# A change to a kernel

A Trainium2 kernel in Tile. Each change is traced through the code before it is run; then its result is given, and at the end why.

## The inputs

From the reference program:

~~~python
D_MODEL = 1024
BATCH = 1
SEQ = 1024
DEPTH = 1
CHUNK = 64
SGU_BLOCK = 128
SGU_WIDTH = D_MODEL
SGU_GROUPS = 8
SGU_GROUP_DIM = SGU_WIDTH // SGU_GROUPS
RWKV_HEAD = 64
RWKV_WIDTH = D_MODEL
RWKV_HEADS = RWKV_WIDTH // RWKV_HEAD
DECAY_LORA = max(32, int(round(1.8 * D_MODEL ** 0.5 / 32)) * 32)
ICLR_LORA = max(32, int(round(1.8 * D_MODEL ** 0.5 / 32)) * 32)
GATE_LORA = max(32, int(round(0.6 * D_MODEL ** 0.8 / 32)) * 32)
D_FF = int(round(8 * D_MODEL / 3 / 128)) * 128
CONV_WIDTH = 3
LN_EPS = 1e-5
GN_EPS = 64e-5
ALPHA = (2.0 * DEPTH) ** 0.25
BETA = (8.0 * DEPTH) ** -0.25
SHIFT_W = 3 * RWKV_WIDTH + DECAY_LORA + ICLR_LORA + GATE_LORA
IN_COLS = 2 * SGU_WIDTH + SHIFT_W + 2 * D_MODEL
IN_SPLITS = [SGU_WIDTH, 2 * SGU_WIDTH, 2 * SGU_WIDTH + SHIFT_W]
RWKV_SPLITS = [RWKV_WIDTH, 2 * RWKV_WIDTH, 3 * RWKV_WIDTH, 3 * RWKV_WIDTH + DECAY_LORA,
               3 * RWKV_WIDTH + DECAY_LORA + ICLR_LORA]
_first_inputs = setup_inputs
~~~

The reference program's inputs, by name, type and shape:

~~~text
x: float32 [1, 1024, 1024]
ln_in_g: float32 [1024]
ln_in_b: float32 [1024]
w_in: float32 [1, 1024, 7456]
b_gate: float32 [1, 2048]
mu_shift: float32 [1, 3360]
sgu_ln_g: float32 [1, 1024]
sgu_ln_b: float32 [1, 1024]
w_s: float32 [1, 8, 128, 128]
b_s: float32 [1, 8, 128]
w0: float32 [1, 1024]
w2: float32 [1, 64, 1024]
a0: float32 [1, 1024]
a2: float32 [1, 64, 1024]
g2: float32 [1, 160, 1024]
k_k: float32 [1, 1024]
k_a: float32 [1, 1024]
r_k: float32 [1, 16, 64]
lnx_g: float32 [1, 1024]
lnx_b: float32 [1, 1024]
w_o: float32 [1, 1024, 1024]
ln1_g: float32 [1, 1024]
ln1_b: float32 [1, 1024]
w_up: float32 [1, 1024, 5376]
conv_w: float32 [1, 3, 2688]
conv_b: float32 [1, 2688]
w_down: float32 [1, 2688, 1024]
ln2_g: float32 [1, 1024]
ln2_b: float32 [1, 1024]
~~~

## The kernel

This version passes the check below. Parts that the changes do not touch are left out, as marked.

~~~python
from contextlib import ExitStack
import numpy as np
import concourse.bass as bass
from concourse import mybir
from concourse._compat import with_exitstack
from concourse.masks import make_identity
F32 = mybir.dt.float32
F32R = mybir.dt.float32r
AF = mybir.ActivationFunctionType
ALU = mybir.AluOpType
AX = mybir.AxisListType
P = 128
D = 1024
S = 1024
HT = 512
KT = 8
NCH = 8
NPAIR = 8
FF = 2688
NF = FF // P
GRP = 3
ALPHA = 2.0 ** 0.25
LN_EPS = 1e-5
GN_EPS = 64e-5
DECAY_C = float(np.exp(-0.5))
C_W0, C_A0, C_KK, C_KA, C_RK, C_LG, C_LB = (8 * i for i in range(7))
C_BGA, C_BGB, C_MUR, C_MUK, C_MUV = (56 + 8 * i for i in range(5))
C_MUL = 96
C_CW = 99
C_CB = C_CW + 3 * NF
NPAR = C_CB + NF
T_U, T_V, T_R, T_K, T_VAL, T_L, T_GA, T_GB = 0, 8, 16, 24, 32, 40, 43, 51
@with_exitstack
def hybrid_block(ctx: ExitStack, tc, x, w_in, w_loc, pars, rows, bs, ws, w2a2, g2, w_o, w_up, w_dn, out):
    nc = tc.nc
    V, A, G, T = nc.vector, nc.scalar, nc.gpsimd, nc.tensor
    const = ctx.enter_context(tc.tile_pool(name="const", bufs=1))
    dram = ctx.enter_context(tc.tile_pool(name="dram", bufs=1, space=bass.MemoryType.DRAM))
    tiny = ctx.enter_context(tc.tile_pool(name="tiny", bufs=4))
    xl_d = dram.tile([KT, P, D], F32, name="xl_d")
    v_d = dram.tile([KT, P, KT, P], F32, name="v_d")
    m_d = dram.tile([KT, P, S], F32, name="m_d")
    a_d = [dram.tile([64, 1040], F32, name=f"a_d{i}") for i in range(2)]
    y_d = [dram.tile([64, 1040], F32, name=f"y_d{i}") for i in range(2)]
    x_d = [dram.tile([64, 1040], F32, name=f"x_d{i}") for i in range(2)]
    ident = const.tile([P, P], F32, name="ident")
    make_identity(nc, ident)
    par = const.tile([P, NPAR], F32, name="par")
    nc.sync.dma_start(par, pars)
    omu = const.tile([P, 27], F32, name="omu")
    V.tensor_scalar(omu, par[:, C_MUR:C_MUR + 27], -1.0, 1.0, ALU.mult, ALU.add)
    oka = const.tile([P, 8], F32, name="oka")
    V.tensor_scalar(oka, par[:, C_KA:C_KA + 8], -1.0, 1.0, ALU.mult, ALU.add)
    eps_ln = const.tile([P, 1], F32, name="eps_ln")
    G.memset(eps_ln, LN_EPS)
    eps_gn = const.tile([P, 1], F32, name="eps_gn")
    G.memset(eps_gn, GN_EPS)
    bones = const.tile([P, P], F32, name="bones")
# ... lines 59 to 61 left out
    cm = const.tile([P, P], F32, name="cm")
    V.scalar_tensor_tensor(cm, bones, -1.0 / 64.0, ident, ALU.mult, ALU.add)
    b2 = bones.rearrange("p (h c) -> p h c", h=2)[:, :, 0]
    tri = const.tile([P, P], F32, name="tri")
    G.memset(tri, 1.0)
    for q in range(2):
        rs = slice(64 * q, 64 * q + 64)
        G.affine_select(out=tri[rs, 0:64], in_=tri[rs, 0:64], pattern=[[1, 64]], compare_op=ALU.is_gt,
                        fill=0.0, base=0, channel_multiplier=-1)
        G.affine_select(out=tri[rs, 64:128], in_=tri[rs, 64:128], pattern=[[1, 64]], compare_op=ALU.is_ge,
                        fill=0.0, base=0, channel_multiplier=-1)
    msk1 = const.tile([P, 64], F32, name="msk1")
    msk2 = const.tile([P, 64], F32, name="msk2")
# ... lines 75 to 84 left out
        G.affine_select(out=msk1[o:o + 32, c:c + 16], in_=msk1[o:o + 32, c:c + 16], pattern=[[0, 16]],
                        compare_op=ALU.is_ge, fill=0.0, base=-16, channel_multiplier=1)
    smask = const.tile([P, HT], F32, name="smask")
    G.memset(smask, 1.0)
    G.memset(smask.rearrange("p (c t) -> p c t", t=64)[:, :, 0:1], 0.0)
    def rstd_of(var, eps, scale=1.0, n=1, tag="rs"):
        s = tiny.tile([P, n], F32, name="rs_s", tag=tag + "s")
        A.activation(s, var, AF.Sqrt, bias=eps, scale=scale)
        r = tiny.tile([P, n], F32, name="rs_r", tag=tag + "r")
        V.reciprocal(r, s)
        return r
    def layer_norm(dst, src, g_bc, b_bc):
        st = tiny.tile([P, 2, 6], F32, name="ln_st")
        for q in range(2):
            V.bn_stats(st[:, q, :], src[:, q * HT:(q + 1) * HT])
        mv = tiny.tile([P, 2], F32, name="ln_mv")
        V.bn_aggr(mv, st)
        r = rstd_of(mv[:, 1:2], eps_ln)
        V.tensor_scalar(dst, src, mv[:, 0:1], r, ALU.subtract, ALU.mult)
        V.tensor_tensor(dst, dst, g_bc, ALU.mult)
        G.tensor_tensor(dst, dst, b_bc, ALU.add)
    def split(hi, lo, raw, hi_eng="a", lo_eng="g"):
        if hi_eng == "a":
            A.copy(hi, raw)
        else:
            V.tensor_copy(hi, raw)
        (G if lo_eng == "g" else V).tensor_tensor(lo, raw, hi.bitcast(F32), ALU.subtract)
    def mm3(ps, lh, ll, rh, rl, first, last):
        T.matmul(ps, lh, rh, start=first, stop=False)
        T.matmul(ps, lh, rl, start=False, stop=False)
        T.matmul(ps, ll, rh, start=False, stop=last)
    st_t = ExitStack()
    tpool = st_t.enter_context(tc.tile_pool(name="tpool", bufs=1))
    xh = [tpool.tile([P, KT, HT], F32R, name=f"xh{h}") for h in range(2)]
    xlo = [tpool.tile([P, KT, HT], F32R, name=f"xlo{h}") for h in range(2)]
    with ExitStack() as st:
        ap = st.enter_context(tc.tile_pool(name="ap", bufs=1))
        aw = st.enter_context(tc.tile_pool(name="aw", bufs=3))
        ps_t = st.enter_context(tc.tile_pool(name="ps_ta", bufs=3, space=bass.MemoryType.PSUM))
        ps_v = st.enter_context(tc.tile_pool(name="ps_va", bufs=4, space=bass.MemoryType.PSUM))
        zrow = ap.tile([64, 1040], F32, name="zrow")
# ... lines 126 to 129 left out
        bc = [ap.tile([P, D], F32, name=f"bc{i}") for i in range(4)]
        for i in range(4):
            nc.scalar.dma_start(bc[i], rows[i:i + 1, :].partition_broadcast(P))
        wvh = [ap.tile([P, D], F32R, name=f"wvh{k}") for k in range(KT)]
        wvl = [ap.tile([P, D], F32R, name=f"wvl{k}") for k in range(KT)]
        for n in range(KT):
            h, off = n // 4, (n % 4) * P
            xt = aw.tile([P, D], F32, name="xt")
# ... lines 138 to 140 left out
            for q in range(2):
                pt = ps_t.tile([P, 4, P], F32, name="pt")
# ... lines 143 to 147 left out
        for k in range(KT):
            wr = aw.tile([P, D], F32, name="wvr")
            nc.sync.dma_start(wr, w_loc[k])
            split(wvh[k], wvl[k], wr, lo_eng="v" if k % 2 else "g")
        for n in range(KT):
            h, off = n // 4, (n % 4) * P
            vt = aw.tile([P, D], F32, name="vt")
            for j in range(2):
                pv = ps_v.tile([P, HT], F32, name="pv")
# ... lines 157 to 163 left out
    with ExitStack() as st:
        ep = st.enter_context
        lo_p = ep(tc.tile_pool(name="lora", bufs=1))
        wp = ep(tc.tile_pool(name="wp", bufs=2))
        fp = ep(tc.tile_pool(name="fp", bufs=6))
        b1 = ep(tc.tile_pool(name="b1", bufs=1))
        b2p = ep(tc.tile_pool(name="b2p", bufs=2))
        ivp = ep(tc.tile_pool(name="ivp", bufs=3))
        sm = ep(tc.tile_pool(name="sm", bufs=2))
        ps_m = ep(tc.tile_pool(name="ps_m", bufs=2, space=bass.MemoryType.PSUM))
        ps_p = ep(tc.tile_pool(name="ps_p", bufs=3, space=bass.MemoryType.PSUM))
        ps_c = ep(tc.tile_pool(name="ps_c", bufs=2, space=bass.MemoryType.PSUM))
        ps_y = ep(tc.tile_pool(name="ps_y", bufs=1, space=bass.MemoryType.PSUM))
        def load_w(t):
            wr = wp.tile([P, D], F32, name="wr", bufs=1)
            nc.sync.dma_start(wr, w_in[t])
            wh = wp.tile([P, D], F32R, name="wh")
            wl = wp.tile([P, D], F32R, name="wl")
            split(wh, wl, wr)
            return wh, wl
        def gemm(w, h, m=P):
            ps = ps_m.tile([P, HT], F32, name="ps")
            for k in range(KT):
                mm3(ps[0:m, :], w[0][:, k * P:k * P + m], w[1][:, k * P:k * P + m],
                    xh[h][:, k, :], xlo[h][:, k, :], k == 0, k == KT - 1)
            return ps
        def shifted(dst, ps, prev, mu, om, m=P):
            sh = b2p.tile([P, HT + 1], F32, name="sh")
            if prev is None:
                G.memset(sh[0:m, 0:1], 0.0)
            else:
                G.tensor_copy(sh[0:m, 0:1], prev[0:m, HT:HT + 1])
            A.mul(sh[0:m, 1:HT + 1], ps[0:m, :], mu[0:m])
            V.scalar_tensor_tensor(dst, ps[0:m, :], om[0:m], sh[0:m, 0:HT], ALU.mult, ALU.add)
            return sh
        wa = lo_p.tile([P, S], F32, name="wa")
        gd0 = lo_p.tile([P, S], F32, name="gd0")
        gd1 = lo_p.tile([32, S], F32, name="gd1")
        for i, (dst, m) in enumerate(((wa, P), (gd0, P), (gd1, 32))):
            w = load_w(T_L + i)
            prev = None
            for h in range(2):
                ps = gemm(w, h, m)
                sl = dst[:, h * HT:(h + 1) * HT]
                prev = shifted(sl, ps, prev, par[:, C_MUL + i:C_MUL + i + 1], omu[:, 24 + i:25 + i], m)
                if i == 0:
                    A.activation(sl[0:64], sl[0:64], AF.Tanh)
                else:
                    A.activation(sl, sl, AF.Sigmoid)
        gen = {}
        def stage_g(p):
            for nm, base, mc in (("k", T_K, 1), ("r", T_R, 0), ("v", T_VAL, 2)):
                w = load_w(base + p)
                prev = None
                for h in range(2):
                    ps = gemm(w, h)
                    dst = b2p.tile([P, HT], F32, name="t_" + nm)
                    prev = shifted(dst, ps, prev, par[:, C_MUR + 8 * mc + p:C_MUR + 8 * mc + p + 1],
                                   omu[:, 8 * mc + p:8 * mc + p + 1])
                    gen[nm, p, h] = dst
            l2 = b2p.tile([P, P], F32, name="l2")
            nc.sync.dma_start(l2, w2a2[:, p * P:(p + 1) * P])
            lg = b2p.tile([P, P], F32, name="lg")
            nc.sync.dma_start(lg, g2[0:P, p * P:(p + 1) * P])
            lg1 = b2p.tile([32, P], F32, name="lg1")
            nc.sync.dma_start(lg1, g2[P:160, p * P:(p + 1) * P])
            gen["lw", p] = (l2, lg, lg1)
        def c8(t):
            return t.rearrange("p (c t) -> p c t", t=64)
        HD = (slice(0, 64), slice(64, 128))
        def stage_prep(p, h):
            pc = lambda base: par[:, base + p:base + p + 1]
            l2, lg, lg1 = gen["lw", p]
            hs = slice(h * HT, (h + 1) * HT)
            r, k, v = gen["r", p, h], gen["k", p, h], gen["v", p, h]
            psw = ps_p.tile([P, HT], F32, name="pp")
            T.matmul(psw, l2[0:64, :], wa[0:64, hs], start=True, stop=True)
            sg = fp.tile([P, HT], F32, name="f")
            A.activation(sg, psw, AF.Sigmoid, bias=pc(C_W0))
            psa = ps_p.tile([P, HT], F32, name="pp")
            T.matmul(psa, l2[64:128, :], wa[64:128, hs], start=True, stop=True)
            a = fp.tile([P, HT], F32, name="f")
            A.activation(a, psa, AF.Sigmoid, bias=pc(C_A0))
            cs = fp.tile([P, HT], F32, name="f")
            V.tensor_tensor_scan(cs, smask, sg, 0.0, ALU.mult, ALU.add)
            gam = b2p.tile([P, NCH, 65], F32, name="gam")
            G.memset(gam[:, :, 0:1], 1.0)
            A.activation(gam[:, :, 1:65], c8(cs), AF.Exp, scale=-DECAY_C)
            gin = fp.tile([P, HT], F32, name="f")
            A.activation(gin, cs, AF.Exp, scale=DECAY_C)
            sq = fp.tile([P, HT], F32, name="f")
            A.activation(sq, k, AF.Square, scale=pc(C_KK))
            pk = ps_p.tile([P, HT], F32, name="pp")
            for i in range(4):
                T.matmul(pk[:, 2 * i:2 * i + 2], sq[:, i * P:(i + 1) * P], b2, start=True, stop=True)
            mx = tiny.tile([P, 8], F32, name="mx")
            V.tensor_scalar_max(mx, pk[:, 0:8], 1e-24)
            sr = tiny.tile([P, 8], F32, name="sr")
            A.activation(sr, mx, AF.Sqrt)
            rn = tiny.tile([P, 8], F32, name="rn")
            V.reciprocal(rn, sr)
            prn = ps_p.tile([P, HT], F32, name="pp")
            for i in range(4):
                for hd in range(2):
                    T.matmul(prn[HD[hd], i * P:(i + 1) * P], rn[:, 2 * i + hd:2 * i + hd + 1].to_broadcast([P, 64]),
                             ident, start=True, stop=True)
            kkn = fp.tile([P, HT], F32, name="f")
            V.scalar_tensor_tensor(kkn, k, pc(C_KK), prn, ALU.mult, ALU.mult)
            ar = [b2p.tile([P, NCH, 2, 64], F32, name=f"ar{hd}") for hd in range(2)]
            bk = b1.tile([P, NCH, 2, 64], F32, name="bk")
            t1 = fp.tile([P, HT], F32, name="f")
            V.tensor_tensor(t1, kkn, a, ALU.mult)
            t2 = fp.tile([P, HT], F32, name="f")
            V.tensor_scalar(t2, a, pc(C_KA), oka[:, p:p + 1], ALU.mult, ALU.add)
            kh = fp.tile([P, HT], F32, name="f")
            V.tensor_tensor(kh, t2, k, ALU.mult)
            for hd in range(2):
                rs = HD[hd]
                V.scalar_tensor_tensor(ar[hd][rs, :, 0, :], c8(kkn)[rs], -1.0, gam[rs, :, 0:64], ALU.mult, ALU.mult)
                V.tensor_tensor(ar[hd][rs, :, 1, :], c8(r)[rs], gam[rs, :, 1:65], ALU.mult)
                V.tensor_tensor(bk[rs, :, hd, :], c8(t1)[rs], c8(gin)[rs], ALU.mult)
                V.tensor_tensor(bk[rs, :, 1 - hd, :], c8(kh)[rs], c8(gin)[rs], ALU.mult)
            bo = fp.tile([P, HT], F32, name="f")
            V.scalar_tensor_tensor(bo, r, pc(C_RK), kh, ALU.mult, ALU.mult)
            psb = ps_p.tile([P, HT], F32, name="pp")
            T.matmul(psb, bones, bo, start=True, stop=True)
            bv = b2p.tile([P, HT], F32, name="bv")
            V.tensor_tensor(bv, psb, v, ALU.mult)
            nb = b2p.tile([P, NCH, 2, 64], F32, name="nb")
            for hd in range(2):
                rs = HD[hd]
                ot = HD[1 - hd]
                for q in range(2):
                    pg = ps_p.tile([P, 4, 2, 64], F32, name="pp")
# ... lines 298 to 302 left out
                    V.tensor_tensor(nb[rs, cc, :, :], pg[rs], tb[rs], ALU.mult)
                    V.tensor_tensor(ar[hd][ot, cc, :, :], pg[ot], tb[ot], ALU.mult)
            bkt = b1.tile([P, NCH, P], F32, name="bkt")
            for q in range(2):
                pb = ps_p.tile([P, 4, P], F32, name="pp")
                for c in range(4):
                    T.transpose(pb[:, c, :], bk[:, 4 * q + c, :, :], ident)
                A.copy(bkt[:, 4 * q:4 * q + 4, :], pb)
            sv = [b1.tile([P, NCH, 64], F32, name=f"sv{hd}") for hd in range(2)]
            uv = [b1.tile([P, NCH, 64], F32, name=f"uv{hd}") for hd in range(2)]
            pv = ps_p.tile([P, NCH, 64], F32, name="pp")
# ... lines 314 to 317 left out
            for hd in range(2):
                ot = HD[1 - hd]
                A.copy(sv[hd][ot], pv[ot])
                V.tensor_copy(uv[hd][ot], pv[ot])
            i = h
            av = a_d[i].rearrange("(h c b) e -> h c (b e)", h=2, c=NCH)[:, :, 0:4096]
            for hd in range(2):
                nc.sync.dma_start(av[hd].rearrange("c (s t) -> s c t", t=64), nb[HD[hd], :, 0, :])
            da = b1.tile([64, 16, 16], F32, name="da")
            nc.sync.dma_start(da, a_d[i][:, 0:1024].rearrange("u (s t) -> u s t", t=64)[:, :, 0:16])
            yd = b1.tile([64, 16, 16], F32, name="yd")
            E = V
            E.tensor_copy(yd, da)
            E.memset(yd.rearrange("u s t -> u (s t)")[:, 0:256:17], 1.0)
            for s in range(1, 15):
                n = 15 - s
                tm = b1.tile([64, 64], F32, name="tm", bufs=2)
# ... lines 335 to 338 left out
            xd = b1.tile([64, 16, 16], F32, name="xd")
            E.tensor_copy(xd, yd.rearrange("u s t -> u t s"))
            y1 = ivp.tile([P, NCH, 64], F32, name="iv")
            x1 = ivp.tile([P, NCH, 64], F32, name="iv")
            for src, dd, dst in ((yd, y_d[i], y1), (xd, x_d[i], x1)):
                nc.sync.dma_start(dd[:, 0:1024].rearrange("u (s t) -> u s t", t=64)[:, :, 0:16], src)
                dv = dd.rearrange("(h c b) e -> h c (b e)", h=2, c=NCH)[:, :, 0:4096]
                for hd in range(2):
                    nc.sync.dma_start(dst[HD[hd]], dv[hd].rearrange("c (s t) -> s c t", t=64))
            def prod(lhs, rhs):
                pr = ps_p.tile([P, NCH, 64], F32, name="pp")
                for c in range(NCH):
                    for rs in HD:
                        T.matmul(pr[rs, c, :], lhs[rs, c], rhs[rs, c], start=True, stop=True)
                return pr
            def mb(m):
                return m.unsqueeze(1).to_broadcast([P, NCH, 64])
            a0 = nb[:, :, 0, :]
            r1 = ivp.tile([P, NCH, 64], F32, name="iv")
            V.tensor_tensor(r1, prod(a0, x1), mb(msk1), ALU.mult)
            x2, y2 = x1, y1
            px2 = prod(y1, r1)
            py2 = prod(r1, y1)
            V.tensor_tensor(x2, px2, x1, ALU.add)
            V.tensor_tensor(y2, py2, y1, ALU.add)
            r2 = ivp.tile([P, NCH, 64], F32, name="iv")
            V.tensor_tensor(r2, prod(a0, x2), mb(msk2), ALU.mult)
            y3 = b2p.tile([P, NCH, 64], F32, name="y3")
            V.tensor_tensor(y3, prod(r2, y2), y2, ALU.add)
            gen["u", p, h] = (ar, bkt, sv, uv, nb, y3, gam, bv)
        carry = {}
        def stage_chain(p, h):
            ar, bkt, sv, uv, nb, y3, gam, bv = gen["u", p, h]
# ... lines 372 to 377 left out
            py = ps_y.tile([P, NCH, 64], F32, name="py")
            for c in range(NCH):
                lastc = h == 1 and c == NCH - 1
                px = ps_c.tile([P, 64], F32, name="pc")
                for hd in range(2):
                    T.matmul(px[HD[hd], :], ar[hd][:, c, 0, :], sv[hd][:, c, :], start=True, stop=True)
                xs = sm.tile([P, 64], F32, name="xs")
# ... lines 385 to 387 left out
                if not lastc:
                    sgm = sm.tile([P, 64], F32, name="sgm")
# ... lines 390 to 392 left out
                pu = ps_c.tile([P, 64], F32, name="pc")
                for rs in HD:
                    T.matmul(pu[rs, :], y3[rs, c, :], xs[rs, :], start=True, stop=True)
                V.tensor_copy(uv[0][HD[0], c, :], pu[HD[0], :])
                A.copy(uv[1][HD[1], c, :], pu[HD[1], :])
                if not lastc:
                    pst = ps_c.tile([P, 64], F32, name="pc")
                    for hd in range(2):
                        T.matmul(pst[HD[hd], :], bkt[:, c, HD[hd]], uv[hd][:, c, :], start=True, stop=True)
                    if c == NCH - 1:
                        cr = sm.tile([P, 64], F32, name="cr", bufs=1)
# ... lines 404 to 410 left out
                for hd in range(2):
                    rs = HD[hd]
                    T.matmul(py[rs, c, :], nb[rs, c, 1, :], uv[hd][rs, c, :], start=False, stop=True)
            l2, lg, lg1 = gen["lw", p]
            pc = lambda base: par[:, base + p:base + p + 1]
            hs = slice(h * HT, (h + 1) * HT)
            yq = fp.tile([P, NCH, 64], F32, name="f")
            A.activation(yq, py, AF.Square)
            ssq = tiny.tile([P, NCH], F32, name="ssq")
            V.tensor_reduce(ssq, yq, AX.X, ALU.add)
            rg = rstd_of(ssq, eps_gn, scale=1.0 / 64.0, n=NCH, tag="gn")
            yn = fp.tile([P, NCH, 64], F32, name="f")
            V.tensor_tensor(yn, py, rg.unsqueeze(2).to_broadcast([P, NCH, 64]), ALU.mult)
            pt = ps_p.tile([P, HT], F32, name="pp")
            for c in range(NCH):
                for rs in HD:
                    T.matmul(pt[rs, c * 64:c * 64 + 64], yn[rs, c, :], ident[rs, rs], start=True, stop=True)
            yf = fp.tile([P, HT], F32, name="f")
            A.activation(yf, pt, AF.Identity, bias=pc(C_LB), scale=pc(C_LG))
            G.tensor_tensor(yf, yf, bv, ALU.add)
            psg = ps_p.tile([P, HT], F32, name="pp")
            T.matmul(psg, lg, gd0[:, hs], start=True, stop=False)
            T.matmul(psg, lg1, gd1[:, hs], start=False, stop=True)
            yb = b2p.tile([P, HT], F32, name="yb", bufs=3)
            V.tensor_tensor(yb, yf, psg, ALU.mult)
            gen["yb", p, h] = yb
        def stage_sgu(p):
            wst = b1.tile([P, P], F32, name="wst")
            nc.scalar.dma_start(wst, ws[p])
            bsb = b1.tile([P, P], F32, name="bsb")
            nc.scalar.dma_start(bsb, bs[p:p + 1, :].partition_broadcast(P))
            pw = ps_p.tile([P, P], F32, name="pp")
            T.transpose(pw, wst, ident)
            wsT = b1.tile([P, P], F32, name="wst")
            A.copy(wsT[0:64, :], pw[0:64, :])
            A.copy(wsT[64:128, 64:128], pw[64:128, 64:128])
            G.memset(wsT[64:128, 0:64], 0.0)
            wu = load_w(T_U + p)
            gus = []
            for h in range(2):
                vt = fp.tile([P, 4, P], F32, name="f")
                nc.scalar.dma_start(vt, v_d[p][:, 4 * h:4 * h + 4, :])
                pz = ps_p.tile([P, 4, P], F32, name="pp")
                for n in range(4):
                    T.matmul(pz[:, n, :], vt[:, n, :], wsT, start=True, stop=True)
                zt = fp.tile([P, 4, P], F32, name="f")
                V.tensor_tensor(zt, pz, bsb.unsqueeze(1).to_broadcast([P, 4, P]), ALU.add)
                pu = gemm(wu, h)
                gu = b2p.tile([P, HT], F32, name="gu")
                A.activation(gu, pu, AF.Gelu)
                G.tensor_tensor(gu, gu, zt.rearrange("p n c -> p (n c)"), ALU.mult)
                gus.append(gu)
            wg = load_w(T_GA + p)
            for h in range(2):
                pg = gemm(wg, h)
                ga = fp.tile([P, HT], F32, name="f")
                A.activation(ga, pg, AF.Sigmoid, bias=par[:, C_BGA + p:C_BGA + p + 1])
                V.tensor_tensor(gus[h], gus[h], ga, ALU.mult)
            wb = load_w(T_GB + p)
            for h in range(2):
                pb = gemm(wb, h)
                gb = fp.tile([P, HT], F32, name="f")
                A.activation(gb, pb, AF.Sigmoid, bias=par[:, C_BGB + p:C_BGB + p + 1])
                G.tensor_tensor(gb, gb, gen["yb", p, h], ALU.mult)
                V.tensor_tensor(gus[h], gus[h], gb, ALU.add)
                nc.scalar.dma_start(m_d[p][:, h * HT:(h + 1) * HT], gus[h])
        stage_g(0)
        stage_prep(0, 0)
        for p in range(NPAIR):
            stage_chain(p, 0)
            stage_prep(p, 1)
            if p + 1 < NPAIR:
                stage_g(p + 1)
            if p > 0:
                stage_sgu(p - 1)
            stage_chain(p, 1)
            if p + 1 < NPAIR:
                stage_prep(p + 1, 0)
        stage_sgu(NPAIR - 1)
    st_t.close()
    xp = ctx.enter_context(tc.tile_pool(name="xp", bufs=1))
    x1h = [xp.tile([P, KT, HT], F32R, name=f"x1h{h}") for h in range(2)]
    x1l = [xp.tile([P, KT, HT], F32R, name=f"x1l{h}") for h in range(2)]
    acc = [xp.tile([P, D], F32, name=f"acc{n}") for n in range(KT)]
    with ExitStack() as st:
        ep = st.enter_context
        wo = ep(tc.tile_pool(name="wo", bufs=1))
        ow = ep(tc.tile_pool(name="ow", bufs=2))
        ps_o = ep(tc.tile_pool(name="ps_o", bufs=4, space=bass.MemoryType.PSUM))
        ps_t = ep(tc.tile_pool(name="ps_to", bufs=3, space=bass.MemoryType.PSUM))
        bc = [wo.tile([P, D], F32, name=f"bo{i}") for i in range(2)]
# ... lines 502 to 504 left out
        for k in range(KT):
            wr = ow.tile([P, D], F32, name="wor")
            nc.sync.dma_start(wr, w_o[k * P:(k + 1) * P, :])
            woh.append(wo.tile([P, D], F32R, name=f"woh{k}"))
            wol.append(wo.tile([P, D], F32R, name=f"wol{k}"))
            split(woh[k], wol[k], wr, lo_eng="v" if k % 2 else "g")
        for n in range(KT):
            h, off = n // 4, (n % 4) * P
            mr = ow.tile([P, KT, P], F32, name="wor")
            nc.sync.dma_start(mr, m_d[:, :, n * P:(n + 1) * P].rearrange("k p t -> p k t"))
            mh = ow.tile([P, KT, P], F32R, name="mh")
            ml = ow.tile([P, KT, P], F32R, name="ml")
            split(mh, ml, mr, lo_eng="v")
            nc.scalar.dma_start(acc[n], xl_d[n])
            for j in range(2):
                js = slice(j * HT, (j + 1) * HT)
                po = ps_o.tile([P, HT], F32, name="po")
# ... lines 522 to 525 left out
            for q in range(2):
                pt = ps_t.tile([P, 4, P], F32, name="pt2")
# ... lines 528 to 532 left out
    with ExitStack() as st:
        ep = st.enter_context
        fw = ep(tc.tile_pool(name="fw", bufs=2))
        fs = ep(tc.tile_pool(name="fs", bufs=2))
        hp = ep(tc.tile_pool(name="hp", bufs=GRP + 1))
        ps_u = ep(tc.tile_pool(name="ps_u", bufs=4, space=bass.MemoryType.PSUM))
        ps_d = ep(tc.tile_pool(name="ps_d", bufs=4, space=bass.MemoryType.PSUM))
        b2c = [fs.tile([P, D], F32, name=f"bf{i}", bufs=1) for i in range(2)]
        for i in range(2):
            nc.scalar.dma_start(b2c[i], rows[6 + i:7 + i, :].partition_broadcast(P))
        def load2(src, bufs):
            wr = fw.tile([P, D], F32, name="wr2")
            nc.sync.dma_start(wr, src)
            wh = fw.tile([P, D], F32R, name=f"fh{bufs}", bufs=bufs)
            wl = fw.tile([P, D], F32R, name=f"fl{bufs}", bufs=bufs)
            split(wh, wl, wr)
            return wh, wl
        def up(w, h):
            ps = ps_u.tile([P, HT], F32, name="pu")
            for k in range(KT):
                mm3(ps, w[0][:, k * P:(k + 1) * P], w[1][:, k * P:(k + 1) * P],
                    x1h[h][:, k, :], x1l[h][:, k, :], k == 0, k == KT - 1)
            return ps
        for g in range(NF // GRP):
            hh, hl, wd = [], [], []
            for f in range(g * GRP, (g + 1) * GRP):
                wg = load2(w_up[f], 2)
                wv = load2(w_up[NF + f], 2)
                th = hp.tile([P, S], F32R, name="th")
                tl = hp.tile([P, S], F32R, name="tl")
                gb = fs.tile([P, S + 2], F32, name="gb", bufs=1)
                G.memset(gb[:, 0:2], 0.0)
                cw = lambda i: par[:, C_CW + i * NF + f:C_CW + i * NF + f + 1]
                for h in range(2):
# ... lines 567 to 569 left out
                    t0 = fs.tile([P, HT], F32, name="t0")
# ... lines 571 to 581 left out
            for n in range(KT):
                ns = slice(n * P, (n + 1) * P)
                for j in range(2):
                    js = slice(j * HT, (j + 1) * HT)
                    po = ps_d.tile([P, HT], F32, name="pd")
# ... lines 587 to 592 left out
                if g == NF // GRP - 1:
                    layer_norm(acc[n], acc[n], b2c[0], b2c[1])
                    nc.sync.dma_start(out[n * P:(n + 1) * P, :], acc[n])
def _col_tiles(w):
    k, c = w.shape
    n = (c + P - 1) // P
    if n * P != c:
        w = np.concatenate([w, np.zeros((k, n * P - c), w.dtype)], 1)
    return np.ascontiguousarray(w.reshape(k // P, P, n, P).transpose(2, 1, 0, 3).reshape(n, P, (k // P) * P))
def _cols(v):
    v = np.asarray(v).reshape(-1)
    n = (v.size + P - 1) // P
    v = np.concatenate([v, np.zeros(n * P - v.size, v.dtype)])
    return v.reshape(n, P).T
def _layout(inp):
    g = {k: np.asarray(v) for k, v in inp.items()}
    w_in = g["w_in"][0]
    sh = w_in[:, 2048:5408]
    parts = [w_in[:, 0:1024], w_in[:, 1024:2048], sh[:, 0:1024], sh[:, 1024:2048], sh[:, 2048:3072],
             sh[:, 3072:3360], w_in[:, 5408:6432], w_in[:, 6432:7456]]
    mu = g["mu_shift"][0]
    cw = g["conv_w"][0]
    pars = [g["w0"], g["a0"], g["k_k"], g["k_a"], g["r_k"], g["lnx_g"], g["lnx_b"], g["b_gate"],
            mu, cw[0], cw[1], cw[2], g["conv_b"]]
    rows = [g["ln_in_g"], g["ln_in_b"], g["sgu_ln_g"][0], g["sgu_ln_b"][0], g["ln1_g"][0], g["ln1_b"][0],
            g["ln2_g"][0], g["ln2_b"][0]]
    c = np.ascontiguousarray
    return [
        c(g["x"][0]),
        c(np.concatenate([_col_tiles(c(q)) for q in parts], 0)),
        c(parts[1].reshape(KT, P, D)),
        c(np.concatenate([_cols(q) for q in pars], 1)),
        c(np.stack(rows)),
        c(g["b_s"][0]),
        c(g["w_s"][0]),
        c(np.concatenate([g["w2"][0], g["a2"][0]], 0)),
        c(g["g2"][0]),
        c(g["w_o"][0]),
        _col_tiles(c(g["w_up"][0])),
        c(g["w_down"][0]),
    ]
def kernel(**inputs):
# ... lines 635 to 637 left out
    nc = _bacc.Bacc("TRN2", target_bir_lowering=False, num_devices=1)
    arrays, args = {}, []
    for i, a in enumerate(_layout(inputs)):
        arrays[f"in_{i}_dram"] = a
        args.append(nc.dram_tensor(f"in_{i}_dram", a.shape, mybir.dt.from_np(a.dtype), kind="ExternalInput").ap())
    args.append(nc.dram_tensor("out_0_dram", (S, D), F32, kind="ExternalOutput").ap())
# ... lines 644 to 648 left out
~~~

## The check

Each version is built for the chip and then run in the instruction-level simulator with its race detector on. The run must end, and the outputs must be finite and agree with the reference within bounds. A version can fail by a data race, a semaphore race, a deadlock, NaN or inf, wrong values, a read of memory that it has not written, or a refusal by the build. The simulator fills memory that was never written with NaN and refuses most reads of bytes that still belong to an earlier tile. Tile gives a tile its slot at its first write; tiles of one tag take their slots in the order in which the code first writes them, while other ready work may be reordered; a deadlock over slots is found when the kernel is built.

## Change 1, to the kernel above

~~~diff
--- before.py
+++ after.py
@@ -31,7 +31,7 @@
 NPAR = C_CB + NF
 T_U, T_V, T_R, T_K, T_VAL, T_L, T_GA, T_GB = 0, 8, 16, 24, 32, 40, 43, 51
 @with_exitstack
-def hybrid_block(ctx: ExitStack, tc, x, w_in, w_loc, pars, rows, bs, ws, w2a2, g2, w_o, w_up, w_dn, out):
+def hybrid_block(ctx: ExitStack, tc, x, w_in, w_loc, pars, rows, bs, ws, lor, w_o, w_up, w_dn, out):
     nc = tc.nc
     V, A, G, T = nc.vector, nc.scalar, nc.gpsimd, nc.tensor
     const = ctx.enter_context(tc.tile_pool(name="const", bufs=1))
@@ -84,7 +84,7 @@
         c = o % 64
         G.affine_select(out=msk1[o:o + 32, c:c + 16], in_=msk1[o:o + 32, c:c + 16], pattern=[[0, 16]],
                         compare_op=ALU.is_ge, fill=0.0, base=-16, channel_multiplier=1)
-    smask = const.tile([P, HT], F32, name="smask")
+    smask = const.tile([P, P], F32, name="smask")
     G.memset(smask, 1.0)
     G.memset(smask.rearrange("p (c t) -> p c t", t=64)[:, :, 0:1], 0.0)
     def rstd_of(var, eps, scale=1.0, n=1, tag="rs"):
@@ -165,15 +165,16 @@
         ep = st.enter_context
         lo_p = ep(tc.tile_pool(name="lora", bufs=1))
         wp = ep(tc.tile_pool(name="wp", bufs=2))
-        fp = ep(tc.tile_pool(name="fp", bufs=6))
+        fp = ep(tc.tile_pool(name="fp", bufs=2))
         b1 = ep(tc.tile_pool(name="b1", bufs=1))
         b2p = ep(tc.tile_pool(name="b2p", bufs=2))
-        ivp = ep(tc.tile_pool(name="ivp", bufs=3))
         sm = ep(tc.tile_pool(name="sm", bufs=2))
         ps_m = ep(tc.tile_pool(name="ps_m", bufs=2, space=bass.MemoryType.PSUM))
         ps_p = ep(tc.tile_pool(name="ps_p", bufs=3, space=bass.MemoryType.PSUM))
         ps_c = ep(tc.tile_pool(name="ps_c", bufs=2, space=bass.MemoryType.PSUM))
         ps_y = ep(tc.tile_pool(name="ps_y", bufs=1, space=bass.MemoryType.PSUM))
+        def ftile(tag="f"):
+            return fp.tile([P, HT], F32, name=tag, tag=tag, bufs={"f": 5, "ff": 2, "fs": 2}[tag])
         def load_w(t):
             wr = wp.tile([P, D], F32, name="wr", bufs=1)
             nc.sync.dma_start(wr, w_in[t])
@@ -188,29 +189,40 @@
                     xh[h][:, k, :], xlo[h][:, k, :], k == 0, k == KT - 1)
             return ps
         def shifted(dst, ps, prev, mu, om, m=P):
-            sh = b2p.tile([P, HT + 1], F32, name="sh")
+            sh = b1.tile([P, HT + 1], F32, name="sh")
             if prev is None:
                 G.memset(sh[0:m, 0:1], 0.0)
             else:
-                G.tensor_copy(sh[0:m, 0:1], prev[0:m, HT:HT + 1])
+                G.tensor_copy(sh[0:m, 0:1], prev[0:m, :])
             A.mul(sh[0:m, 1:HT + 1], ps[0:m, :], mu[0:m])
             V.scalar_tensor_tensor(dst, ps[0:m, :], om[0:m], sh[0:m, 0:HT], ALU.mult, ALU.add)
-            return sh
+            if prev is not None:
+                return None
+            cr = tiny.tile([P, 1], F32, name="shc")
+            G.tensor_copy(cr[0:m, :], sh[0:m, HT:HT + 1])
+            return cr
         wa = lo_p.tile([P, S], F32, name="wa")
         gd0 = lo_p.tile([P, S], F32, name="gd0")
-        gd1 = lo_p.tile([32, S], F32, name="gd1")
-        for i, (dst, m) in enumerate(((wa, P), (gd0, P), (gd1, 32))):
+        gd1 = lo_p.tile([P, 256], F32, name="gd1")
+        for i, (dst, m) in enumerate(((wa, P), (gd0, P), (None, 32))):
             w = load_w(T_L + i)
             prev = None
             for h in range(2):
                 ps = gemm(w, h, m)
-                sl = dst[:, h * HT:(h + 1) * HT]
+                sl = ftile()[0:32, :] if dst is None else dst[:, h * HT:(h + 1) * HT]
                 prev = shifted(sl, ps, prev, par[:, C_MUL + i:C_MUL + i + 1], omu[:, 24 + i:25 + i], m)
                 if i == 0:
                     A.activation(sl[0:64], sl[0:64], AF.Tanh)
                 else:
                     A.activation(sl, sl, AF.Sigmoid)
+                if dst is None:
+                    for q in range(2):
+                        o = 32 * (2 * h + q)
+                        nc.scalar.dma_start(gd1[o:o + 32, :], sl[:, 256 * q:256 * q + 256])
         gen = {}
+        HD = (slice(0, 64), slice(64, 128))
+        def c8(t):
+            return t.rearrange("p (c t) -> p c t", t=64)
         def stage_g(p):
             for nm, base, mc in (("k", T_K, 1), ("r", T_R, 0), ("v", T_VAL, 2)):
                 w = load_w(base + p)
@@ -221,37 +233,31 @@
                     prev = shifted(dst, ps, prev, par[:, C_MUR + 8 * mc + p:C_MUR + 8 * mc + p + 1],
                                    omu[:, 8 * mc + p:8 * mc + p + 1])
                     gen[nm, p, h] = dst
-            l2 = b2p.tile([P, P], F32, name="l2")
-            nc.sync.dma_start(l2, w2a2[:, p * P:(p + 1) * P])
-            lg = b2p.tile([P, P], F32, name="lg")
-            nc.sync.dma_start(lg, g2[0:P, p * P:(p + 1) * P])
-            lg1 = b2p.tile([32, P], F32, name="lg1")
-            nc.sync.dma_start(lg1, g2[P:160, p * P:(p + 1) * P])
-            gen["lw", p] = (l2, lg, lg1)
-        def c8(t):
-            return t.rearrange("p (c t) -> p c t", t=64)
-        HD = (slice(0, 64), slice(64, 128))
-        def stage_prep(p, h):
+            lw = b2p.tile([P, 3, P], F32, name="lw")
+            nc.sync.dma_start(lw, lor[p])
+            gen["lw", p] = lw
+        def stage_a(p, h):
             pc = lambda base: par[:, base + p:base + p + 1]
-            l2, lg, lg1 = gen["lw", p]
+            lw = gen["lw", p]
             hs = slice(h * HT, (h + 1) * HT)
             r, k, v = gen["r", p, h], gen["k", p, h], gen["v", p, h]
             psw = ps_p.tile([P, HT], F32, name="pp")
-            T.matmul(psw, l2[0:64, :], wa[0:64, hs], start=True, stop=True)
-            sg = fp.tile([P, HT], F32, name="f")
-            A.activation(sg, psw, AF.Sigmoid, bias=pc(C_W0))
+            T.matmul(psw, lw[0:64, 0, :], wa[0:64, hs], start=True, stop=True)
+            cs = ftile()
+            A.activation(cs, psw, AF.Sigmoid, bias=pc(C_W0))
             psa = ps_p.tile([P, HT], F32, name="pp")
-            T.matmul(psa, l2[64:128, :], wa[64:128, hs], start=True, stop=True)
-            a = fp.tile([P, HT], F32, name="f")
+            T.matmul(psa, lw[64:128, 0, :], wa[64:128, hs], start=True, stop=True)
+            a = ftile()
             A.activation(a, psa, AF.Sigmoid, bias=pc(C_A0))
-            cs = fp.tile([P, HT], F32, name="f")
-            V.tensor_tensor_scan(cs, smask, sg, 0.0, ALU.mult, ALU.add)
+            for i in range(4):
+                ss = slice(i * P, (i + 1) * P)
+                V.tensor_tensor_scan(cs[:, ss], smask, cs[:, ss], 0.0, ALU.mult, ALU.add)
             gam = b2p.tile([P, NCH, 65], F32, name="gam")
             G.memset(gam[:, :, 0:1], 1.0)
             A.activation(gam[:, :, 1:65], c8(cs), AF.Exp, scale=-DECAY_C)
-            gin = fp.tile([P, HT], F32, name="f")
+            gin = ftile()
             A.activation(gin, cs, AF.Exp, scale=DECAY_C)
-            sq = fp.tile([P, HT], F32, name="f")
+            sq = ftile()
             A.activation(sq, k, AF.Square, scale=pc(C_KK))
             pk = ps_p.tile([P, HT], F32, name="pp")
             for i in range(4):
@@ -267,28 +273,21 @@
                 for hd in range(2):
                     T.matmul(prn[HD[hd], i * P:(i + 1) * P], rn[:, 2 * i + hd:2 * i + hd + 1].to_broadcast([P, 64]),
                              ident, start=True, stop=True)
-            kkn = fp.tile([P, HT], F32, name="f")
-            V.scalar_tensor_tensor(kkn, k, pc(C_KK), prn, ALU.mult, ALU.mult)
             ar = [b2p.tile([P, NCH, 2, 64], F32, name=f"ar{hd}") for hd in range(2)]
             bk = b1.tile([P, NCH, 2, 64], F32, name="bk")
-            t1 = fp.tile([P, HT], F32, name="f")
+            kkn = ftile()
+            V.scalar_tensor_tensor(kkn, k, pc(C_KK), prn, ALU.mult, ALU.mult)
+            t1 = ftile()
             V.tensor_tensor(t1, kkn, a, ALU.mult)
-            t2 = fp.tile([P, HT], F32, name="f")
-            V.tensor_scalar(t2, a, pc(C_KA), oka[:, p:p + 1], ALU.mult, ALU.add)
-            kh = fp.tile([P, HT], F32, name="f")
-            V.tensor_tensor(kh, t2, k, ALU.mult)
+            V.tensor_scalar(a, a, pc(C_KA), oka[:, p:p + 1], ALU.mult, ALU.add)
+            V.tensor_tensor(a, a, k, ALU.mult)
+            kh = a
             for hd in range(2):
                 rs = HD[hd]
-                V.scalar_tensor_tensor(ar[hd][rs, :, 0, :], c8(kkn)[rs], -1.0, gam[rs, :, 0:64], ALU.mult, ALU.mult)
-                V.tensor_tensor(ar[hd][rs, :, 1, :], c8(r)[rs], gam[rs, :, 1:65], ALU.mult)
+                G.tensor_tensor(ar[hd][rs, :, 1, :], c8(r)[rs], gam[rs, :, 1:65], ALU.mult)
                 V.tensor_tensor(bk[rs, :, hd, :], c8(t1)[rs], c8(gin)[rs], ALU.mult)
                 V.tensor_tensor(bk[rs, :, 1 - hd, :], c8(kh)[rs], c8(gin)[rs], ALU.mult)
-            bo = fp.tile([P, HT], F32, name="f")
-            V.scalar_tensor_tensor(bo, r, pc(C_RK), kh, ALU.mult, ALU.mult)
-            psb = ps_p.tile([P, HT], F32, name="pp")
-            T.matmul(psb, bones, bo, start=True, stop=True)
-            bv = b2p.tile([P, HT], F32, name="bv")
-            V.tensor_tensor(bv, psb, v, ALU.mult)
+                V.scalar_tensor_tensor(ar[hd][rs, :, 0, :], c8(kkn)[rs], -1.0, gam[rs, :, 0:64], ALU.mult, ALU.mult)
             nb = b2p.tile([P, NCH, 2, 64], F32, name="nb")
             for hd in range(2):
                 rs = HD[hd]
@@ -302,14 +301,18 @@
                     cc = slice(4 * q, 4 * q + 4)
                     V.tensor_tensor(nb[rs, cc, :, :], pg[rs], tb[rs], ALU.mult)
                     V.tensor_tensor(ar[hd][ot, cc, :, :], pg[ot], tb[ot], ALU.mult)
-            bkt = b1.tile([P, NCH, P], F32, name="bkt")
+            i = h
+            av = a_d[i].rearrange("(h c b) e -> h c (b e)", h=2, c=NCH)[:, :, 0:4096]
+            for hd in range(2):
+                nc.sync.dma_start(av[hd].rearrange("c (s t) -> s c t", t=64), nb[HD[hd], :, 0, :])
+            bkt = b2p.tile([P, NCH, P], F32, name="bkt")
             for q in range(2):
                 pb = ps_p.tile([P, 4, P], F32, name="pp")
                 for c in range(4):
                     T.transpose(pb[:, c, :], bk[:, 4 * q + c, :, :], ident)
                 A.copy(bkt[:, 4 * q:4 * q + 4, :], pb)
-            sv = [b1.tile([P, NCH, 64], F32, name=f"sv{hd}") for hd in range(2)]
-            uv = [b1.tile([P, NCH, 64], F32, name=f"uv{hd}") for hd in range(2)]
+            sv = [b2p.tile([P, NCH, 64], F32, name=f"sv{hd}") for hd in range(2)]
+            uv = [b2p.tile([P, NCH, 64], F32, name=f"uv{hd}") for hd in range(2)]
             pv = ps_p.tile([P, NCH, 64], F32, name="pp")
             for c in range(NCH):
                 for hd in range(2):
@@ -319,10 +322,16 @@
                 ot = HD[1 - hd]
                 A.copy(sv[hd][ot], pv[ot])
                 V.tensor_copy(uv[hd][ot], pv[ot])
+            bo = ftile()
+            V.scalar_tensor_tensor(bo, r, pc(C_RK), kh, ALU.mult, ALU.mult)
+            psb = ps_p.tile([P, HT], F32, name="pp")
+            T.matmul(psb, bones, bo, start=True, stop=True)
+            bv = b2p.tile([P, HT], F32, name="bv", bufs=3)
+            V.tensor_tensor(bv, psb, v, ALU.mult)
+            gen["u", p, h] = (ar, bkt, sv, uv, nb, gam, bv)
+        def stage_b(p, h):
+            nb = gen["u", p, h][4]
             i = h
-            av = a_d[i].rearrange("(h c b) e -> h c (b e)", h=2, c=NCH)[:, :, 0:4096]
-            for hd in range(2):
-                nc.sync.dma_start(av[hd].rearrange("c (s t) -> s c t", t=64), nb[HD[hd], :, 0, :])
             da = b1.tile([64, 16, 16], F32, name="da")
             nc.sync.dma_start(da, a_d[i][:, 0:1024].rearrange("u (s t) -> u s t", t=64)[:, :, 0:16])
             yd = b1.tile([64, 16, 16], F32, name="yd")
@@ -338,9 +347,9 @@
                 E.tensor_tensor(yd[:, 0:s, s + 1:16], yd[:, 0:s, s + 1:16], tv, ALU.add)
             xd = b1.tile([64, 16, 16], F32, name="xd")
             E.tensor_copy(xd, yd.rearrange("u s t -> u t s"))
-            y1 = ivp.tile([P, NCH, 64], F32, name="iv")
-            x1 = ivp.tile([P, NCH, 64], F32, name="iv")
-            for src, dd, dst in ((yd, y_d[i], y1), (xd, x_d[i], x1)):
+            y1 = b1.tile([P, NCH, 64], F32, name="iy")
+            x1 = b1.tile([P, NCH, 64], F32, name="ix")
+            for src, dd, dst in ((xd, x_d[i], x1), (yd, y_d[i], y1)):
                 nc.sync.dma_start(dd[:, 0:1024].rearrange("u (s t) -> u s t", t=64)[:, :, 0:16], src)
                 dv = dd.rearrange("(h c b) e -> h c (b e)", h=2, c=NCH)[:, :, 0:4096]
                 for hd in range(2):
@@ -354,21 +363,21 @@
             def mb(m):
                 return m.unsqueeze(1).to_broadcast([P, NCH, 64])
             a0 = nb[:, :, 0, :]
-            r1 = ivp.tile([P, NCH, 64], F32, name="iv")
+            r1 = b1.tile([P, NCH, 64], F32, name="ir")
             V.tensor_tensor(r1, prod(a0, x1), mb(msk1), ALU.mult)
-            x2, y2 = x1, y1
             px2 = prod(y1, r1)
             py2 = prod(r1, y1)
-            V.tensor_tensor(x2, px2, x1, ALU.add)
-            V.tensor_tensor(y2, py2, y1, ALU.add)
-            r2 = ivp.tile([P, NCH, 64], F32, name="iv")
-            V.tensor_tensor(r2, prod(a0, x2), mb(msk2), ALU.mult)
+            V.tensor_tensor(x1, px2, x1, ALU.add)
+            V.tensor_tensor(y1, py2, y1, ALU.add)
+            r2 = b1.tile([P, NCH, 64], F32, name="ir")
+            V.tensor_tensor(r2, prod(a0, x1), mb(msk2), ALU.mult)
             y3 = b2p.tile([P, NCH, 64], F32, name="y3")
-            V.tensor_tensor(y3, prod(r2, y2), y2, ALU.add)
-            gen["u", p, h] = (ar, bkt, sv, uv, nb, y3, gam, bv)
+            V.tensor_tensor(y3, prod(r2, y1), y1, ALU.add)
+            gen["y3", p, h] = y3
         carry = {}
         def stage_chain(p, h):
-            ar, bkt, sv, uv, nb, y3, gam, bv = gen["u", p, h]
+            ar, bkt, sv, uv, nb, gam, bv = gen["u", p, h]
+            y3 = gen["y3", p, h]
             for hd in range(2):
                 rs = HD[hd]
                 if h == 0:
@@ -394,7 +403,7 @@
                 for rs in HD:
                     T.matmul(pu[rs, :], y3[rs, c, :], xs[rs, :], start=True, stop=True)
                 V.tensor_copy(uv[0][HD[0], c, :], pu[HD[0], :])
-                A.copy(uv[1][HD[1], c, :], pu[HD[1], :])
+                V.tensor_copy(uv[1][HD[1], c, :], pu[HD[1], :])
                 if not lastc:
                     pst = ps_c.tile([P, 64], F32, name="pc")
                     for hd in range(2):
@@ -411,27 +420,32 @@
                 for hd in range(2):
                     rs = HD[hd]
                     T.matmul(py[rs, c, :], nb[rs, c, 1, :], uv[hd][rs, c, :], start=False, stop=True)
-            l2, lg, lg1 = gen["lw", p]
+            yq = ftile("ff")
+            A.activation(yq, py.rearrange("p c t -> p (c t)"), AF.Square)
+            ssq = tiny.tile([P, NCH], F32, name="ssq")
+            V.tensor_reduce(ssq, c8(yq), AX.X, ALU.add)
+            rg = rstd_of(ssq, eps_gn, scale=1.0 / 64.0, n=NCH, tag="gn")
+            yn = ftile("ff")
+            V.tensor_tensor(c8(yn), py, rg.unsqueeze(2).to_broadcast([P, NCH, 64]), ALU.mult)
+            gen["yn", p, h] = c8(yn)
+        def stage_fin(p, h):
+            yn, lw, bv = gen["yn", p, h], gen["lw", p], gen["u", p, h][6]
             pc = lambda base: par[:, base + p:base + p + 1]
             hs = slice(h * HT, (h + 1) * HT)
-            yq = fp.tile([P, NCH, 64], F32, name="f")
-            A.activation(yq, py, AF.Square)
-            ssq = tiny.tile([P, NCH], F32, name="ssq")
-            V.tensor_reduce(ssq, yq, AX.X, ALU.add)
-            rg = rstd_of(ssq, eps_gn, scale=1.0 / 64.0, n=NCH, tag="gn")
-            yn = fp.tile([P, NCH, 64], F32, name="f")
-            V.tensor_tensor(yn, py, rg.unsqueeze(2).to_broadcast([P, NCH, 64]), ALU.mult)
             pt = ps_p.tile([P, HT], F32, name="pp")
             for c in range(NCH):
                 for rs in HD:
                     T.matmul(pt[rs, c * 64:c * 64 + 64], yn[rs, c, :], ident[rs, rs], start=True, stop=True)
-            yf = fp.tile([P, HT], F32, name="f")
+            yf = ftile("ff")
             A.activation(yf, pt, AF.Identity, bias=pc(C_LB), scale=pc(C_LG))
             G.tensor_tensor(yf, yf, bv, ALU.add)
             psg = ps_p.tile([P, HT], F32, name="pp")
-            T.matmul(psg, lg, gd0[:, hs], start=True, stop=False)
-            T.matmul(psg, lg1, gd1[:, hs], start=False, stop=True)
-            yb = b2p.tile([P, HT], F32, name="yb", bufs=3)
+            T.matmul(psg, lw[:, 1, :], gd0[:, hs], start=True, stop=False)
+            for q in range(2):
+                o = 32 * (2 * h + q)
+                T.matmul(psg[:, 256 * q:256 * q + 256], lw[o:o + 32, 2, :], gd1[o:o + 32, :], start=False, stop=q == 1,
+                         tile_position=(o, 0))
+            yb = b2p.tile([P, HT], F32, name="yb")
             V.tensor_tensor(yb, yf, psg, ALU.mult)
             gen["yb", p, h] = yb
         def stage_sgu(p):
@@ -439,53 +453,61 @@
             nc.scalar.dma_start(wst, ws[p])
             bsb = b1.tile([P, P], F32, name="bsb")
             nc.scalar.dma_start(bsb, bs[p:p + 1, :].partition_broadcast(P))
-            pw = ps_p.tile([P, P], F32, name="pp")
+            pw = ps_m.tile([P, P], F32, name="ps")
             T.transpose(pw, wst, ident)
             wsT = b1.tile([P, P], F32, name="wst")
             A.copy(wsT[0:64, :], pw[0:64, :])
             A.copy(wsT[64:128, 64:128], pw[64:128, 64:128])
             G.memset(wsT[64:128, 0:64], 0.0)
-            wu = load_w(T_U + p)
             gus = []
             for h in range(2):
-                vt = fp.tile([P, 4, P], F32, name="f")
+                vt = fp.tile([P, 4, P], F32, name="fv", bufs=1)
                 nc.scalar.dma_start(vt, v_d[p][:, 4 * h:4 * h + 4, :])
-                pz = ps_p.tile([P, 4, P], F32, name="pp")
+                pz = ps_m.tile([P, 4, P], F32, name="ps")
                 for n in range(4):
                     T.matmul(pz[:, n, :], vt[:, n, :], wsT, start=True, stop=True)
-                zt = fp.tile([P, 4, P], F32, name="f")
-                V.tensor_tensor(zt, pz, bsb.unsqueeze(1).to_broadcast([P, 4, P]), ALU.add)
+                gu = b2p.tile([P, HT], F32, name="gu")
+                V.tensor_tensor(gu.rearrange("p (n c) -> p n c", c=P), pz,
+                                bsb.unsqueeze(1).to_broadcast([P, 4, P]), ALU.add)
+                gus.append(gu)
+            wu = load_w(T_U + p)
+            for h in range(2):
                 pu = gemm(wu, h)
-                gu = b2p.tile([P, HT], F32, name="gu")
-                A.activation(gu, pu, AF.Gelu)
-                G.tensor_tensor(gu, gu, zt.rearrange("p n c -> p (n c)"), ALU.mult)
-                gus.append(gu)
+                tu = ftile("fs")
+                A.activation(tu, pu, AF.Gelu)
+                G.tensor_tensor(gus[h], gus[h], tu, ALU.mult)
             wg = load_w(T_GA + p)
             for h in range(2):
                 pg = gemm(wg, h)
-                ga = fp.tile([P, HT], F32, name="f")
+                ga = ftile("fs")
                 A.activation(ga, pg, AF.Sigmoid, bias=par[:, C_BGA + p:C_BGA + p + 1])
                 V.tensor_tensor(gus[h], gus[h], ga, ALU.mult)
             wb = load_w(T_GB + p)
             for h in range(2):
                 pb = gemm(wb, h)
-                gb = fp.tile([P, HT], F32, name="f")
+                gb = ftile("fs")
                 A.activation(gb, pb, AF.Sigmoid, bias=par[:, C_BGB + p:C_BGB + p + 1])
                 G.tensor_tensor(gb, gb, gen["yb", p, h], ALU.mult)
                 V.tensor_tensor(gus[h], gus[h], gb, ALU.add)
                 nc.scalar.dma_start(m_d[p][:, h * HT:(h + 1) * HT], gus[h])
+        NU = 2 * NPAIR
         stage_g(0)
-        stage_prep(0, 0)
-        for p in range(NPAIR):
-            stage_chain(p, 0)
-            stage_prep(p, 1)
-            if p + 1 < NPAIR:
-                stage_g(p + 1)
-            if p > 0:
+        stage_a(0, 0)
+        stage_b(0, 0)
+        stage_a(0, 1)
+        stage_g(1)
+        for u in range(NU):
+            p, h = divmod(u, 2)
+            stage_chain(p, h)
+            if u + 1 < NU:
+                stage_b(*divmod(u + 1, 2))
+            if u + 2 < NU:
+                stage_a(*divmod(u + 2, 2))
+            if h == 0 and p > 0:
                 stage_sgu(p - 1)
-            stage_chain(p, 1)
-            if p + 1 < NPAIR:
-                stage_prep(p + 1, 0)
+            stage_fin(p, h)
+            if h == 1 and p + 2 < NPAIR:
+                stage_g(p + 2)
         stage_sgu(NPAIR - 1)
     st_t.close()
     xp = ctx.enter_context(tc.tile_pool(name="xp", bufs=1))
@@ -617,6 +639,8 @@
     rows = [g["ln_in_g"], g["ln_in_b"], g["sgu_ln_g"][0], g["sgu_ln_b"][0], g["ln1_g"][0], g["ln1_b"][0],
             g["ln2_g"][0], g["ln2_b"][0]]
     c = np.ascontiguousarray
+    lor = np.stack([np.concatenate([g["w2"][0], g["a2"][0]], 0), g["g2"][0][0:P],
+                    np.tile(g["g2"][0][P:160], (4, 1))])
     return [
         c(g["x"][0]),
         c(np.concatenate([_col_tiles(c(q)) for q in parts], 0)),
@@ -625,8 +649,7 @@
         c(np.stack(rows)),
         c(g["b_s"][0]),
         c(g["w_s"][0]),
-        c(np.concatenate([g["w2"][0], g["a2"][0]], 0)),
-        c(g["g2"][0]),
+        c(lor.reshape(3, P, NPAIR, P).transpose(2, 1, 0, 3)),
         c(g["w_o"][0]),
         _col_tiles(c(g["w_up"][0])),
         c(g["w_down"][0]),
@@ -635,7 +658,7 @@
     import concourse.bacc as _bacc
     import concourse.tile as _tile
     from concourse.bass_utils import run_bass_kernel_spmd as _run
-    nc = _bacc.Bacc("TRN2", target_bir_lowering=False, num_devices=1)
+    nc = _bacc.Bacc("TRN2", target_bir_lowering=False, num_devices=1, dynamic_dma_scratch_size=1024)
     arrays, args = {}, []
     for i, a in enumerate(_layout(inputs)):
         arrays[f"in_{i}_dram"] = a
~~~

### Trace

1. The diff, hunk by hunk.
- Signature and `_layout`: `w2a2`, `g2` merge into `lor` [8,128,3,128].
- `smask` shrinks to [128,128].
- Pool `fp`: tags `f` 5 slots, `ff` 2, `fs` 2, `fv` 1; `ivp` removed.
- `shifted`: `sh` moves to `b1` (1 slot); carry `shc` in `tiny`.
- `gd1` becomes [128,256], filled by SBUF-to-SBUF DMAs.
- `stage_a`: in-place scan on `cs`, in-place `a`; `bkt`, `sv`, `uv` move to `b2p` (2 slots); `bv` 3 slots.
- `stage_b`: tags `iy`, `ix`, `ir`, 1 slot each.
- `stage_chain`: one copy moves to VectorE; `yq`, `yn` in `ff`.
- `stage_fin`: `yf` in `ff`; two 32-row matmuls into `psg`; `yb` 2 slots.
- `stage_sgu`: `pw`, `pz` move to tag `ps`; `fs`, `fv`.
- New stage order; `dynamic_dma_scratch_size=1024`.

2. `lor` and `gd1`. `w2a2` is [128,1024], `g2[0:128]` is [128,1024], and the tiled 32 rows give [128,1024]. After the transpose `lw[row, i, col]` matches the old `l2`, `lg`, `lg1`. `gd1[o:o+32]` holds half h, columns 256q, with o = 0, 32, 64, 96. All 128 partitions are written before `stage_fin` reads them.

3. `shifted`. At h=0 `cr[0:m]` takes `sh[0:m, 512]`. At h=1 the new `sh` waits only for the readers of the old one, and `prev[0:m, :]` reads `cr`. No cycle forms, and only rows 0:m are read.

4. Scan. `smask` is zero at columns 0 and 64, so each 128-column piece restarts at every 64-column chunk, as before. Input and output `cs[:, ss]` coincide exactly.

5. Does tag `f` fit in 5 slots? The order is `cs`, `a`, `gin`, `sq`, `kkn`, `t1`, `bo`. `t1` is sixth and needs one of the five gone; the last reader of `cs` is the Exp into `gin`, earlier. `bo` finds `sq` freed by the `pk` matmuls. Five slots suffice.

6. Tag `ff`, 2 slots. Unit u writes `yq`, `yn`, then `yf`. `yq` is freed by `tensor_reduce`, so `yf` gets a slot. `yn` is freed by the `pt` matmuls and `yf` by the write of `yb`. That makes `ff` depend on the `yb` slots, checked next.

7. Tag `yb`, now 2 slots. u=0 writes yb(0,0) and u=1 writes yb(0,1). At u=2, `stage_sgu(0)` stands before `stage_fin(1,0)` and reads both through `G.tensor_tensor(gb, gb, gen["yb", p, h], ...)`. Then yb(1,0) takes a slot. At u=14 `stage_sgu(6)` precedes yb(7,0); the final `stage_sgu(7)` reads the last pair. Program order closes this.

8. Tags `ar0/1`, `nb`, `gam`, `bkt`, `sv`, `uv`, 2 slots. `stage_a(u+2)` follows `stage_chain(u)`, the last reader of unit u; `stage_b(u)` ran a trip earlier. Two units are live. `bv`: units u, u+1, u+2 are live until `stage_fin(u)`, which equals its 3 slots.

9. Tag `lw`, 2 slots. lw(0) and lw(1) come in the prologue. `stage_g(p+2)` follows `stage_fin(p,1)`, the last reader of lw(p). Closed.

10. Tags `t_k`, `t_r`, `t_v`, 2 slots. `stage_g(1)` follows `stage_a(0,1)`. `stage_g(2)` ends u=1, whose `stage_a(1,1)` frees the pair of p=1. `stage_g(7)` ends u=11, after `stage_a(6,1)`. Each pair is consumed before the next is written.

11. `y3`, `ir`, `iy`, `ix`. y3(u+1) is written after `stage_chain(u)`. `r2` shares `ir` with `r1`, whose readers `px2` and `py2` come first. Tag `pp` holds `px2` and `py2`, 2 of 3 slots. `a_d[h]`: `stage_a(u+2)` writes it after `stage_b(u)` has read it; it is a pool tile, so Tile tracks the accesses.

12. `stage_sgu`. `pw` in tag `ps` is freed by the two `A.copy` lines; `wsT` waits for `wst`, freed by the transpose. Each `pz` is freed by the add into `gu`. `fv` and `fs` have one reader chain each. PSUM banks stay 2+3+2+1 = 8.

13. SBUF per partition, in bytes. `xh`/`xlo` 65536; `lora` 9216; `wp` 20480; `fp` 10×2048 = 20480. `b2p`: `t_*` 12288, `lw` 3072, `gam` 4160, `ar` 16384, `nb` 8192, `bkt` 8192, `sv`/`uv` 16384, `bv` 6144, `y3`, `yb`, `gu` 12288, total 87104. `b1`: `sh` 2052, `bk` 4096, `da`/`yd`/`xd` 3072, `tm` 512, `iy`/`ix`/`ir` 6144, `wst`/`bsb` 1024, total 16900. `const` about 4000; `sm` and `tiny` about 2800. Sum about 226,600. The limit with a 1024-byte scratch is a little under 229376 − 1024, about 228,200. The margin is near 1,600 bytes, so space is a risk, not a finding.

14. The new gate matmuls into `psg`. `psg` is [128,512] fp32, one bank, all four quadrants. At h=0, q=0 writes columns 0:256 from row tile (0,0) and q=1 writes columns 256:512 from row tile (32,0). At h=1 the tiles are (64,0) and (96,0). Accumulation is right: `start=True` on `T.matmul(psg, lw[:, 1, :], gd0[:, hs], ...)` sets the bits of all 512 columns, and both later matmuls add. The operands start at partition o, matching `tile_position=(o, 0)`.

15. Are the two q matmuls ordered? They are adjacent on TensorE with no wait between them. The Trainium skill, page "PSUM — Partial Sum Buffer", states that different row tiles may not access one bank at the same time and that software must synchronise them. It reports a collision for two such writes into one bank × quadrant, and a different address in the bank does not help. The Trainium skill, page "TensorE: Matmul & The Clock Gate", says matmuls on distinct row groups run concurrently, starting about 4 ns apart. Tile gives two TensorE instructions queue order only, which does not keep row tiles apart. Both write partitions 0:128 of one tile in one bank, so every quadrant is shared.

16. Do the older row-tiled matmuls differ? `prod`, `pu` and `pt` write `[rs]` with rows 0:64 to partitions 0:64 and rows 64:128 to partitions 64:128, so their quadrants are disjoint. `psw` and `psa` use different row tiles but separate tiles, hence separate banks. The old `lg1` matmul used only rows 0:32. The `psg` pair is the first printed case of two row tiles of one tiling mode in one bank × quadrant.

17. The copy moved to VectorE reads `pu[HD[1], :]` from PSUM and writes `uv[1]` in SBUF, which is legal. The GpSimd multiply into `ar` has only SBUF operands, both starting at `rs`. The deciding lines of `stage_chain` are partly left out.

18. Weighing. Slot counts close in program order and the values trace correctly. A refusal for space is possible, but the printed tiles fit with about 1.6 KiB to spare. The pair of matmuls at `tile_position=(o, 0)` into one `psg` bank has nothing ordering it and occurs on every schedule, first in `stage_fin(0,0)` with o = 0 and 32. The forecast is a PSUM bank conflict between two row tiles.

Verdict before the run: it fails with a data race (chance of passing: 24 in 100).

### Result

The version failed with a data race.

~~~text
PsumBankConflict: PSUM bank conflict (core 0): PE WRITE(pp_2518) and the earlier PE WRITE(pp_2518) both use PSUM bank 2, partitions 0-31, and nothing orders them: the earlier instruction is PE instruction #1406 and engine PE is only synchronized with PE instructions through #1387. PSUM collision: two Tensor Engine matmuls from different row tiles (stationary operands at SBUF partitions 0 and 32, tiling mode 32x128) write the same PSUM bank quadrant (partitions 0-127 and 0-127) without ordering. The PE array runs different row tiles of one tiling mode concurrently; on trn2 this is NRT error 1004 (PSUM_COLLISION) at 4 or more fp32 columns per matmul and silently wrong sums at 1-2 columns.
Prior Instruction I-2520 :  PE Matmult out=[dt.float32@pp_2518_set:[[512, 128], [1, 256]]] in=[dt.float32@gd1_993_set:[[256, 32], [1, 256]], dt.float32@lw_1408_set+256:[[384, 32], [1, 128]]] start_tensor_calc=False stop_tensor_calc=False tile_size=(32, 128) tile_position=(0, 0) 
Current Instruction I-2521 :  PE Matmult out=[dt.float32@pp_2518_set+256:[[512, 128], [1, 256]]] in=[dt.float32@gd1_993_set+8192:[[256, 32], [1, 256]], dt.float32@lw_1408_set+12544:[[384, 32], [1, 128]]] start_tensor_calc=False stop_tensor_calc=True tile_size=(32, 128) tile_position=(32, 0)  update:S[PE_49]+=4
~~~

## Trying a fix

Steps 14 and 15 found this fault. Instructions I-2520 and I-2521 are the q=0 and q=1 gate matmuls into pp_2518, bank 2, from partitions 0 and 32. Here each row tile gets its own PSUM tile; separate tiles cost no SBUF.

~~~diff
--- before.py
+++ after.py
@@ -440,12 +440,13 @@
             A.activation(yf, pt, AF.Identity, bias=pc(C_LB), scale=pc(C_LG))
             G.tensor_tensor(yf, yf, bv, ALU.add)
-            psg = ps_p.tile([P, HT], F32, name="pp")
-            T.matmul(psg, lw[:, 1, :], gd0[:, hs], start=True, stop=False)
+            yb = b2p.tile([P, HT], F32, name="yb")
             for q in range(2):
                 o = 32 * (2 * h + q)
-                T.matmul(psg[:, 256 * q:256 * q + 256], lw[o:o + 32, 2, :], gd1[o:o + 32, :], start=False, stop=q == 1,
+                qs = slice(256 * q, 256 * q + 256)
+                psg = ps_p.tile([P, 256], F32, name="pp")
+                T.matmul(psg, lw[:, 1, :], gd0[:, hs][:, qs], start=True, stop=False)
+                T.matmul(psg, lw[o:o + 32, 2, :], gd1[o:o + 32, :], start=False, stop=True,
                          tile_position=(o, 0))
-            yb = b2p.tile([P, HT], F32, name="yb")
-            V.tensor_tensor(yb, yf, psg, ALU.mult)
+                V.tensor_tensor(yb[:, qs], yf[:, qs], psg, ALU.mult)
             gen["yb", p, h] = yb
         def stage_sgu(p):
~~~

Each psg now sees one 32-row tile, after a full-array matmul that opens its own group over the same 256 columns, so the two row tiles write separate banks. SBUF is unchanged. pt and the two psg tiles fill the three pp slots, and each has a reader that needs no later pp tile. The residual risks are the full-array write before a row tile at partition 32, 64 or 96, and a fault that the early stop hid. Chance of passing: 85 in 100.

The patched version passed the check.

The run confirms that one bank per 32-row tile cures the fault; the patched version was not run on a chip. It keeps the four-group `gd1` layout; the full-array `gd0` matmul of q=1 now stands between the two 32-row matmuls. It gives up the single 512-column `gd0` matmul and the single multiply into `yb`, now two each, and `stage_fin` takes three `pp` tiles instead of two. No other printed place shows the slip.

## Why change 1 failed

The deciding rule, in the message and in the Trainium skill, page "PSUM — Partial Sum Buffer", is that different row tiles of one tiling mode must not write one bank × quadrant at once, disjoint columns included. At 256 columns per matmul, above the threshold of 4, a chip would raise error 1004 (not run on a chip). The older passing kernel was protected by having one 32-row matmul, `lg1`, per `psg`, so no such pair existed.

The trace in hindsight. The forecast was right. Step 15 decided it, on the bank, columns and tile positions set out in step 14. Step 13 rested on a rounded `const`, `sm` and `tiny`; recounted, the named parts give 65536 + 9216 + 20480 + 20480 + 87104 + 16900 = 219716 before `const`, `sm` and `tiny`. The run settles the space doubt: the build accepted the failing version, and the patched version passed with the same SBUF tiles. That pass also supports the slot counts of steps 5 to 12, with one more `pp` tile per `stage_fin`, and the left-out lines of step 17. No second fault showed.

To carry over. When matmuls use different row tiles of one tiling mode, whether `tile_position` names them or only the start partitions of their operands do, check whether two of them write one PSUM bank in the same 32-partition quadrant with nothing that orders them. For two row tiles of one tiling mode, disjoint columns of one bank do not separate them, and TensorE queue order does not either.
